# A change to a kernel

A Trainium2 kernel in raw Bass. Each change is traced through the code before it is run; then its result is given, and at the end why.

## The inputs

From the reference program:

~~~python
D_MODEL = 1024
BATCH = 1
SEQ = 256
DEPTH = 2
HEAD_DIM = 64
N_Q_HEADS = 8
N_KV_HEADS = 2
GQA_GROUP = N_Q_HEADS // N_KV_HEADS
ATTN_WIDTH = N_Q_HEADS * HEAD_DIM
KV_WIDTH = N_KV_HEADS * HEAD_DIM
QKV_COLS = ATTN_WIDTH + 2 * KV_WIDTH
CONV_WIDTH = D_MODEL - ATTN_WIDTH
IN_COLS = QKV_COLS + 3 * CONV_WIDTH
D_FF = 2752
BLOCK = 128
WINDOW = 128
N_BUCKETS = 32
MAX_DISTANCE = 128
GRID_W = 64
ROPE_THETA = 10000.0
SHORT_K = 3
HYENA_EMB = 33
HYENA_FILTER_WIDTH = 64
HYENA_MIN_DECAY = math.log(1e-2) / 0.3
HYENA_MAX_DECAY = math.log(1e-2) / 1.5
EPS = 1e-6
NEG_INF = -1e30
N_EVEN = (DEPTH + 1) // 2
N_ODD = DEPTH // 2
N_HEADS = D_MODEL // HEAD_DIM
A_HEADS = N_HEADS // 2
A_BRANCHES = ((128, 1), (512, 4), (2048, 16))
B_HEADS = N_HEADS - A_HEADS
B_Q_RANK = D_MODEL // 4
IDX_HEADS = 8
IDX_DIM = 32
TOPK_MAX = 256
C_HEADS = N_HEADS
C_KV_HEADS = C_HEADS // 8
C_WINDOW = 128
D_FF_2 = 2816
NUM_BUCKETS = 32
MAX_DISTANCE_2 = 2048
N_EVEN_2 = (DEPTH + 1) // 2
def setup_inputs(seed=0):
    out = dict(first_inputs(seed))
    for name, value in second_inputs(seed + 1).items():
        if name != "x":
            out[name + "_2"] = value
    return out
def setup_inputs(seed=0):
    import zlib
    import numpy as np
    out = dict(_drawn_inputs(seed))
    spreads = {}
    factors = {'rel_table': 2.869,
     'a_qk_g': 8.0,
     'a_sink': 8.0,
     'b_conv_b': 5.644,
     'c_qk_g': 8.0,
     'd_conv_b': 3.372,
     'd_f_b1': 3.349,
     'd_f_b2': 3.477,
     'd_f_b3': 3.146,
     'd_f_freq': 4.665,
     'final_g_2': 2.867,
     'hyb_cq_g_2': 4.24,
     'swa_sinks_2': 4.274}
    for name, (base, spread) in spreads.items():
        noise = np.random.default_rng([zlib.crc32(name.encode()), seed]).standard_normal(out[name].shape)
        drawn = base * np.exp(spread * noise) if base else spread * noise
        out[name] = __import__('jax').numpy.asarray(drawn.astype(out[name].dtype))
    for name, factor in factors.items():
        out[name] = (out[name] * factor).astype(out[name].dtype)
    return out
~~~

## The kernel

This version passes the check below. Parts that the changes do not touch are left out, as marked.

~~~python
import math
from contextlib import ExitStack
import numpy as np
import concourse.bass as bass
from concourse import mybir
F32 = mybir.dt.float32
BF16 = mybir.dt.bfloat16
ALU = mybir.AluOpType
ACT = mybir.ActivationFunctionType
AX = mybir.AxisListType
P = 128
D = 1024
# ... lines 13 to 15 left out
NFF = 22
# ... lines 17 to 24 left out
RING = 4
LAND = 2
MODR = 4
AHEAD = 2
# ... lines 29 to 50 left out
STAGES = [("ffn", 66), ("ab", 26), ("ffn", 66), ("ffn", 66), ("cd", 26), ("ffn", 66),
          ("ffn", 66), ("hy", 33), ("ffn", 66), ("ffn", 66), ("sw", 18), ("ffn", 66)]
FIRST = []
_n = 0
for _kind, _blocks in STAGES:
# ... lines 56 to 61 stand in the diff
    return [blocks[cut[s]:cut[s + 1]] for s in range(slots)]
# ... lines 63 to 89 left out
def build(nc, stream, wmod, par, cst, cst0, xT, crow, out):
    scratch = nc.dram_tensor("bias_rows", (4, 16, 512), F32)
    with ExitStack() as ctx:
        def sb(name, shape, dt=F32):
# ... lines 94 to 100 stand in the diff
        condb = sb("condb", [P, D])
# ... lines 102 to 193 left out
            return late_s[0:rows, o - HOT + i:o - HOT + i + (full if w is None else w)]
# ... lines 195 to 200 stand in the diff
        mod_used = sem("mod_used")
        cond_in = sem("cond_in")
        taps_out = sem("taps_out")
        sums_set = sem("sums_set")
        spectrum_ready = sem("spectrum_ready")
        decay_in = sem("decay_in")
        mod_done = sem("mod_done")
        par_in, rest_in, cst_in, cst0_in, x_in = sem("par_in"), sem("rest_in"), sem("cst_in"), sem("cst0_in"), sem("x_in")
        ones_set = sem("ones_set")
        cond_done = sem("cond_done")
        filt_mm, filt_dve, filt_act = sem("filt_mm"), sem("filt_dve"), sem("filt_act")
        rows_ready, rows_saved, bias_in = sem("rows_ready"), sem("rows_saved"), sem("bias_in")
        scaled, sum_ready, rsT_mm, rsT_ready = sem("scaled"), sem("sum_ready"), sem("rsT_mm"), sem("rsT_ready")
        sq_ready, ssq_ready = sem("sq_ready"), sem("ssq_ready")
        affine_ready, h_hi_ready, h_ready = sem("affine_ready"), sem("h_hi_ready"), sem("h_ready")
        gu_ready, silu_done, gated_ready = sem("gu_ready"), sem("silu_done"), sem("gated_ready")
        a_hi_ready, act_ready = sem("a_hi_ready"), sem("act_ready")
        x_updated, acc_done = sem("x_updated"), sem("acc_done")
        proj_mm, proj_evac = sem("proj_mm"), sem("proj_evac")
        mix_mm, mix_dve = sem("mix_mm"), sem("mix_dve")
# ... lines 221 to 233 left out
        ffn_no, proj_no = {}, {}
        nf = np_ = 0
        for i, (kind, _) in enumerate(STAGES):
# ... lines 237 to 243 left out
        for i, (kind, _) in enumerate(STAGES):
# ... lines 245 to 247 left out
        NSTAGE = len(STAGES)
        kinds = [kind for kind, _ in STAGES]
        evac_no = {i: n - (12 if i > kinds.index("cd") else 0) - (8 if i > kinds.index("hy") else 0) for i, n in proj_no.items()}
        STAGE_OF = {kind: i for i, (kind, _) in enumerate(STAGES)}
        AFTER = [FIRST[i] + -(-blocks // 3) for i, (_, blocks) in enumerate(STAGES)]
        ROOT = {}
        for i, (kind, _) in enumerate(STAGES):
# ... lines 255 to 260 left out
        def deferred(n):
            return 6 <= n < NSTAGE
# ... lines 263 to 272 left out
        def _(sp):
            sp.dma_start(condb[:], bass.AP(crow.tensor, 0, [[0, P], [1, D]])).then_inc(cond_in, 16)
            def load_mod(g, k):
# ... lines 276 to 285 stand in the diff
            sp.dma_start(par_s[:, 0:PAR_FIRST], par[:, 0:PAR_FIRST]).then_inc(par_in, 16)
            for k in range(4, KD):
# ... lines 288 to 308 stand in the diff
                        sp.wait_ge(ssq_ready, 3)
                        sp.dma_start(late_s, cst0[:, HOT:CST0_W]).then_inc(decay_in, 16)
            sp.wait_ge(affine_ready, KD * (6 + 1))
            sp.dma_start(out, h).then_inc(out_saved, 16)
            sp.wait_ge(out_saved, 16)
# ... lines 314 to 333 left out
        @block.tensor
# ... lines 335 to 341 stand in the diff
                return mm(o, lhs[1], rhs[0], start=False, stop=stop, skip_group_check=True)
            def weights(t, b, i, j, n=P):
                return [r[:, t % RING, b, i * n + j.start:i * n + j.stop] for r in (ring_hi, ring_lo)]
# ... lines 345 to 390 left out
            def ffn(i):
                f0, t0 = ffn_no[i] * NFF, FIRST[i]
# ... lines 393 to 814 left out
        def _(act):
            fn = nc.scalar.activation
# ... lines 817 to 828 left out
            def filter_squares():
                act.wait_ge(sums_set, 1)
                fn(f_sq, f_sq, ACT.Square).then_inc(filt_act, 1)
            def root(what, t):
                act.wait_ge(recip_ready, 6 if what == "filter" else what[1] + 1 + (what[1] > 4))
                fn(t, t, ACT.Sqrt).then_inc(root_ready, 1)
            def inverse_root(dst, src, scale, step):
# ... lines 836 to 839 left out
                fn(dst, src, ACT.Ln, scale=scale, bias=eps_col[:, 0:1]).then_inc(ln_done, 1)
                inverse_roots.append(step)
                act.wait_ge(ln_done, len(inverse_roots))
                fn(dst, dst, ACT.Exp, scale=-0.5).then_inc(root_ready, 1)
# ... lines 844 to 846 left out
            def squares(n):
                for k in range(KD):
                    act.wait_ge(x_updated if n else x_in, KD * (n - 1) + k + 1 if n else 16)
                    fn(sq[:, k, :], x[:, k, :], ACT.Square).then_inc(sq_ready, 1)
# ... lines 851 to 869 stand in the diff
                if deferred(n):
                    norm_deferred(n)
# ... lines 872 to 883 stand in the diff
                    if n < 6:
                        ins = fn(h_hi[:, k, :], h[:, k, :], ACT.Identity, bias=modT[:, 3 * n, k:k + 1])
                    else:
                        ins = fn(h_hi[:, k, :], h[:, k, :], ACT.Copy)
# ... lines 888 to 901 stand in the diff
                    fn(sig[:, j % 2, :], sig[:, j % 2, :], ACT.Silu).then_inc(silu_done, 1)
                else:
                    act.wait_ge(gu_ready, f * NFF + j + 1)
# ... lines 905 to 915 stand in the diff
                if kind == "cd":
# ... lines 917 to 940 left out
            def pair_out(i, kind, p):
                g, oc = pair_no[i] + p, PAIRS[kind][p][-1]
                act.wait_ge(pair_v, g + 1)
                o = pair_bank(kind, g)
# ... lines 945 to 953 stand in the diff
                    if p < 8:
# ... lines 955 to 1004 stand in the diff
                    act.wait_ge(proj_mm, proj_no[i] + n + 1)
                    fn(proj[:, CHUNKS["cd"][n], :], pw[n % 2][:, 0:S], ACT.Copy).then_inc(proj_evac, 1)
                def base(n):
                    c = CHUNKS["cd"][n] - 6
                    act.wait_ge(proj_mm, proj_no[i] + n + 1)
                    fn(ucv[:, c, :], pw[n % 2][:, 0:S], ACT.Identity, scale=pa("dcw", 12 + c), bias=pa("dcb", c)).then_inc(conv_base, 1)
# ... lines 1011 to 1061 stand in the diff
                    c = CHUNKS["hy"][n]
                    act.wait_ge(proj_mm, proj_no[i] + (n if n < 7 else n - 2) + 1)
                    for tt in range(TT):
                        ins = fn(proj[:, c, tt * P:(tt + 1) * P], hy_bank(n)[:, tt * P:(tt + 1) * P], ACT.Copy, scale=rsT[:, tt:tt + 1])
                    ins.then_inc(val_evac, 1)
                def relu_of(r):
                    w = seen("hy", r // 2)
                    act.wait_ge(idx_scores, r + 1)
# ... lines 1070 to 1142 stand in the diff
                if kind == "hy":
                    mixer_hy(i)
                    continue
# ... lines 1146 to 1163 left out
        def _(dve):
            v = nc.vector
            steps = [0]
# ... lines 1167 to 1222 left out
            def root_of(n):
                dve.wait_ge(ssq_ready, n + 1)
                rsqrt(("norm", n), rs[:], pssq[:, 0:S], 1.0 / D)
            def low_half(n, k):
                dve.wait_ge(h_hi_ready, KD * n + k + 1)
# ... lines 1228 to 1248 stand in the diff
                    norm_deferred(n)
                    return
                if n < 6:
                    dve.wait_ge(mod_done, 3 * n + 2)
# ... lines 1253 to 1262 stand in the diff
                    dve.wait_ge(root_ready, ROOT["norm", 0])
                for k in range(KD + 2):
                    if k < KD:
                        g = ada[:, 0, k:k + 1] if n < 6 else pa("ng2", (n - 6) * KD + k) if n < NSTAGE else pa("fg", k)
                        v.scalar_tensor_tensor(h[:, k, :], x[:, k, :], g, rs[:], ALU.mult, ALU.mult).then_inc(affine_ready, 1)
                    if k >= 2 and n < NSTAGE:
                        c = k - 2
                        dve.wait_ge(h_hi_ready, KD * n + c + 1)
                        if n < 6:
                            ins = v.scalar_tensor_tensor(h_lo[:, c, :], h[:, c, :], modT[:, 3 * n, c:c + 1], h_hi[:, c, :],
                                                         ALU.add, ALU.subtract)
# ... lines 1274 to 1288 stand in the diff
                    done(v.tensor_scalar(ada[:, 2, :], modT[:, 3 * i + 2, :], 1.0 if i % 3 == 1 else 0.5, None, ALU.mult))
                for k in range(KD):
                    if k % 2 == 0 and k < KD - 2:
                        dve.wait_ge(acc_done, 3 * i + k // 2 + 1)
                    elif k == KD - 2:
                        dve.wait_ge(triple_used, AFTER[i])
# ... lines 1295 to 1310 left out
            def ffn(i):
                f0, t0 = ffn_no[i] * NFF, FIRST[i]
                def gated(j):
                    if deferred(i):
                        dve.wait_ge(gu_ready, f0 + j + 1)
# ... lines 1316 to 1318 left out
                    if t0 + j > LAG:
                        dve.wait_ge(triple_used, t0 + j - LAG)
# ... lines 1321 to 1323 left out
                    v.tensor_tensor(a_lo[:, j % (LAG + 1), :], act_in[:, j % 2, :], a_hi[:, j % (LAG + 1), :], ALU.subtract).then_inc(act_ready, 1)
# ... lines 1325 to 1330 left out
                    if i == 2 and j == TAP_AT[-1] + 3:
# ... lines 1332 to 1339 stand in the diff
                gated(NFF - 1)
            def head_norms(i):
# ... lines 1342 to 1348 stand in the diff
# ... lines 1349 to 1383 left out
            def pair_out(i, kind, p):
# ... lines 1385 to 1387 left out
                v.tensor_tensor(o_lo[:, oc, :], acc[:, o:o + S], o_hi[:, oc, :], ALU.subtract).then_inc(pair_o, 1)
            def mixer_sw(i):
                t, n0 = FIRST[i] + 2, proj_no[i]
                def evac(n):
# ... lines 1392 to 1400 left out
                    else:
                        ins = v.tensor_tensor(backwards(c), bank[:, 0:S].rearrange("p (t s) -> p t s", t=TT),
# ... lines 1403 to 1418 stand in the diff
                    if p < 4:
# ... lines 1420 to 1430 stand in the diff
# ... lines 1431 to 1449 left out
                def combine(c):
# ... lines 1451 to 1455 left out
                    v.tensor_tensor(o_lo[:, 4 + c, :], u, o_hi[:, 4 + c, :], ALU.subtract).then_inc(conv_done, 1)
                v.tensor_scalar(rotg[:, 0, :], cs("rot"), pa("cqg", 0), None, ALU.mult)
# ... lines 1458 to 1471 stand in the diff
# ... lines 1472 to 1477 left out
# ... lines 1478 to 1527 stand in the diff
# ... lines 1528 to 1559 left out
# ... lines 1560 to 1573 stand in the diff
                done(ins)
# ... lines 1575 to 1650 stand in the diff
# ... lines 1651 to 1656 left out
# ... lines 1657 to 1690 stand in the diff
# ... lines 1691 to 1697 left out
            for i, (kind, blocks) in enumerate(STAGES):
                norm(i)
                if kind == "ab":
# ... lines 1701 to 1707 stand in the diff
                elif kind == "ab":
                    mixer_ab(i)
                elif kind == "cd":
# ... lines 1711 to 1805 left out
def _stream(a):
    f = np.float32
    blocks = np.zeros((NT, 3, P, D), f)
# ... lines 1809 to 1812 left out
    def ffn(t, w1, w3, w2):
# ... lines 1814 to 1828 left out
    for i, (kind, _) in enumerate(STAGES):
# ... lines 1830 to 1835 left out
        if kind in ("ab", "cd"):
# ... lines 1837 to 1848 left out
            parts = [cols[CHUNKS["hy"]], tiles(a["hyb_w_out_2"][0])]
# ... lines 1850 to 1859 left out
def kernel(**inputs):
# ... lines 1861 to 1865 left out
    arrays = dict(
        stream=_stream(a), wmod=wmod, par=_params(a), cst=cst, cst0=cst0,
# ... lines 1868 to 1877 left out
~~~

## The check

Each version is built for the chip and then run in the instruction-level simulator with its race detector on. The run must end, and the outputs must be finite and agree with the reference within bounds. A version can fail by a data race, a semaphore race, a deadlock, NaN or inf, wrong values, a read of memory that it has not written, or a refusal by the build. The simulator fills memory that was never written with NaN and refuses most reads of bytes that still belong to an earlier tile. The race detector takes semaphore waits and drains, with what follows from them, as order. Queue order serves between TensorE's matmuls and transposes, except in the row-tile case below; on another engine it does not order a compute instruction's write after an earlier compute instruction's read, whatever the distance. It also counts as data races, when nothing orders them, two engines on one PSUM bank and 32-partition quadrant, reads included; two matmuls from different row tiles of one tiling mode into one bank and quadrant; and two Pool instructions in which different Q7 cores both read or both write the same 16 partitions, the cores being counted from each operand's start partition. A wait on an engine's compute instruction covers its earlier compute instructions. Most reads of SBUF or PSUM bytes last written under another tensor's name are refused, padding included.

## Change 1, to the kernel above

~~~diff
--- before.py
+++ after.py
@@ -56,6 +56,32 @@
     FIRST.append(_n)
     _n += -(-_blocks // 3)
 NT = _n
+def split_groups():
+    entry, steps, own, leave = [], {}, {}, {}
+    for i, (kind, blocks) in enumerate(STAGES):
+        f, after = FIRST[i], FIRST[i] + -(-blocks // 3)
+        entry.append([(f + 2, 0), (f + 2, 1)])
+        if kind == "ffn":
+            for j in range(NFF):
+                steps[i, j] = [(f + j + 1, 2)] + ([(f + j + 3, 0), (f + j + 3, 1)] if j < NFF - 1 else [])
+        else:
+            own[i] = [(f + 1, 2), (f + 2, 2)] + [(t, b) for t in range(f + 3, after) for b in range(3) if 3 * (t - f) + b < blocks]
+            leave[i] = [(after, 0), (after, 1), (after + 1, 0), (after + 1, 1), (after, 2)]
+    return entry, steps, own, leave
+ENTRY, STEPS, OWN, LEAVE = split_groups()
+BEGIN = [(0, 0), (0, 1), (1, 0), (1, 1), (0, 2)]
+SPLITS = list(BEGIN)
+for _i, (_kind, _blocks) in enumerate(STAGES):
+    SPLITS += ENTRY[_i]
+    if _kind == "ffn":
+        for _j in range(NFF):
+            SPLITS += STEPS[_i, _j]
+    else:
+        SPLITS += OWN[_i] + LEAVE[_i]
+SPLITS = [(t, b) for t, b in SPLITS if t < NT]
+SPLIT_NO = {s: n + 1 for n, s in enumerate(SPLITS)}
+DOWN_NO = {t: n for n, t in enumerate(sorted(t for t, b in SPLITS if b == 2))}
+DOWN_TRIPLES = sorted(DOWN_NO)
 def spread(first, last, slots):
     blocks = [(g, k) for g in range(first, last) for k in range(KD)]
     cut = [len(blocks) * s // slots for s in range(slots + 1)]
@@ -94,7 +120,8 @@
             return ctx.enter_context(nc.sbuf_tensor(name, shape, dt))
         def sem(name):
             return ctx.enter_context(nc.semaphore(name))
-        land = sb("land", [P, LAND, 3, D])
+        land = sb("land", [P, LAND, 2, D])
+        land_d = sb("land_d", [P, LAND, D])
         ring_hi = sb("ring_hi", [P, RING, 3, D], BF16)
         ring_lo = sb("ring_lo", [P, RING, 3, D], BF16)
         modw = sb("modw", [P, MODR, D])
@@ -195,6 +222,7 @@
         accv = acc[:].rearrange("p (k s) -> p k s", s=S)
         inv_bank = (acc[:, 1536:1536 + S], pw[0][:, 0:S], pw[1][:, 0:S], pw[2][:, 0:S])
         land_load = [sem(f"land_load{i}") for i in range(LAND)]
+        down_load = [sem(f"down_load{i}") for i in range(LAND)]
         hi_ready, lo_ready = sem("hi_ready"), sem("lo_ready")
         triple_used = sem("triple_used")
         mod_load = [sem(f"mod_load{i}") for i in range(MODR)]
@@ -276,10 +304,19 @@
                 if g * KD + k >= MODR:
                     sp.wait_ge(mod_used, g * KD + (k - MODR + 1))
                 sp.dma_start(modw[:, k % MODR, :], wmod[g, k]).then_inc(mod_load[k % MODR], 16)
-            def load_triple(t, slot):
+            def load_pair(t):
+                if t >= NT:
+                    return
                 if t >= LAND:
-                    sp.wait_ge(lo_ready, t * 3 - 3 * (LAND - 1))
-                sp.dma_start(land[:, slot].rearrange("p b n -> p (b n)"), stream[t]).then_inc(land_load[slot], 16)
+                    sp.wait_ge(lo_ready, SPLIT_NO[t - LAND, 1])
+                sp.dma_start(land[:, t % LAND].rearrange("p b n -> p (b n)"), stream[t, :, 0:2 * D]).then_inc(land_load[t % LAND], 16)
+            def load_down(t):
+                if t not in DOWN_NO:
+                    return
+                n = DOWN_NO[t]
+                if n >= LAND:
+                    sp.wait_ge(lo_ready, SPLIT_NO[DOWN_TRIPLES[n - LAND], 2])
+                sp.dma_start(land_d[:, n % LAND], stream[t, :, 2 * D:3 * D]).then_inc(down_load[n % LAND], 16)
             for k in range(4):
                 load_mod(0, k)
             sp.dma_start(x[:], xT).then_inc(x_in, 16)
@@ -288,21 +325,24 @@
                 load_mod(0, k)
             for k in range(4):
                 load_mod(1, k)
-            load_triple(0, 0)
+            load_pair(0)
             for k in range(4, KD):
                 load_mod(1, k)
-            load_triple(1, 1)
+            load_pair(1)
+            load_down(0)
             sp.dma_start(par_s[:, PAR_FIRST:PAR_W], par[:, PAR_FIRST:PAR_W]).then_inc(rest_in, 16)
             sp.dma_start(oh_s[0:33, :], cst0[0:33, 0:HOT]).then_inc(cst0_in, 16)
             for i, (kind, blocks) in enumerate(STAGES):
                 mods = MOD_AT[i] if i in MOD_AT else []
-                for n, t in enumerate(range(FIRST[i] + AHEAD, AFTER[i] + AHEAD)):
+                for n, t in enumerate(range(FIRST[i], AFTER[i])):
                     if n == 1 and i in MOD_AT and i and STAGES[i - 1][0] != "ffn":
                         sp.wait_ge(triple_used, FIRST[i])
                     for g, k in mods[n] if n < len(mods) else []:
                         load_mod(g, k)
-                    if t < NT:
-                        load_triple(t, t % LAND)
+                    if t == 0:
+                        load_pair(2)
+                    load_down(t + 1)
+                    load_pair(t + 3)
                     if i == 0 and n == 1:
                         sp.dma_start(cst_s[:], cst).then_inc(cst_in, 16)
                     if i == 2 and n == 0:
@@ -335,7 +375,7 @@
         def _(pe):
             mm = nc.tensor.matmul
             def await_triple(t, blocks=3):
-                pe.wait_ge(lo_ready, 3 * t + blocks)
+                pe.wait_ge(lo_ready, SPLIT_NO[t, blocks - 1])
             def product(o, lhs, rhs, start, stop):
                 mm(o, lhs[0], rhs[0], start=start, stop=False, skip_group_check=True)
                 mm(o, lhs[0], rhs[1], start=False, stop=False, skip_group_check=True)
@@ -851,19 +891,17 @@
             def norm_deferred(n):
                 kind = STAGES[n][0]
                 warm(ACT.Sqrt)
-                late = STAGES[n - 1][0] == "ffn"
-                if late:
-                    split_high(AFTER[n - 1] - 1 + AHEAD, blocks=(0, 1))
                 for k in range(KD):
                     act.wait_ge(x_updated, KD * (n - 1) + k + 1)
                     fn(h_hi[:, k, :], x[:, k, :], ACT.Copy, scale=pa("ng2", (n - 6) * KD + k)).then_inc(h_hi_ready, 1)
                     if k % 2:
                         for q in (k - 1, k):
                             fn(sq[:, q, :], x[:, q, :], ACT.Square).then_inc(sq_ready, 1)
-                if late:
-                    split_high(AFTER[n - 1] - 1 + AHEAD, blocks=(2,))
-                if kind in ("ffn", "hy"):
-                    split_high(FIRST[n] + AHEAD)
+                split_high(ENTRY[n])
+                if kind == "ffn":
+                    split_high(STEPS[n, 0])
+                if kind == "hy":
+                    split_high(OWN[n][0:2])
                 root(("norm", n), rs[:])
                 warm({"ffn": ACT.Silu, "hy": ACT.Ln, "sw": ACT.Exp}[kind])
             def norm(n):
@@ -872,12 +910,9 @@
                     return
                 if n:
                     warm(ACT.Sqrt)
-                    late = STAGES[n - 1][0] == "ffn"
-                    if late:
-                        split_high(AFTER[n - 1] - 1 + AHEAD, blocks=(0, 1))
                     squares(n)
-                    if late:
-                        split_high(AFTER[n - 1] - 1 + AHEAD, blocks=(2,))
+                    if n < NSTAGE:
+                        split_high(ENTRY[n])
                     root(("norm", n), rs[:])
                 for k in range(KD if n < NSTAGE else 0):
                     act.wait_ge(affine_ready, KD * n + k + 1)
@@ -888,14 +923,27 @@
                     ins.then_inc(h_hi_ready, 1)
                 if n < NSTAGE and STAGES[n][0] in ("ffn", "sw"):
                     warm(ACT.Silu if STAGES[n][0] == "ffn" else ACT.Exp)
-            def split_high(t, blocks=range(3)):
-                if t >= NT:
-                    return
-                act.wait_ge(land_load[t % LAND], 16 * (t // LAND + 1))
-                if t >= RING:
-                    act.wait_ge(triple_used, t - RING + 1)
-                for b in blocks:
-                    fn(ring_hi[:, t % RING, b, :], land[:, t % LAND, b, :], ACT.Copy).then_inc(hi_ready, 1)
+            high = [0]
+            def split_high(group):
+                for t, b in group:
+                    if t >= NT:
+                        continue
+                    assert SPLITS[high[0]] == (t, b), (SPLITS[high[0]], t, b)
+                    high[0] += 1
+                    if b < 2:
+                        act.wait_ge(land_load[t % LAND], 16 * (t // LAND + 1))
+                    else:
+                        act.wait_ge(down_load[DOWN_NO[t] % LAND], 16 * (DOWN_NO[t] // LAND + 1))
+                    if t >= RING:
+                        old = max(i for i in range(NSTAGE) if FIRST[i] <= t - RING)
+                        if kinds[old] == "ffn" and b < 2:
+                            act.wait_ge(gu_ready, ffn_no[old] * NFF + t - RING - FIRST[old] + 1)
+                        else:
+                            act.wait_ge(triple_used, t - RING + 1)
+                    fn(ring_hi[:, t % RING, b, :], land[:, t % LAND, b, :] if b < 2 else land_d[:, DOWN_NO[t] % LAND, :],
+                       ACT.Copy).then_inc(hi_ready, 1)
+            def own_high(i, t, blocks=range(3)):
+                split_high([(t, b) for b in blocks if (t, b) in OWN[i]])
             def silu(f, j):
                 if deferred(i):
                     act.wait_ge(scaled, (f - 4) * NFF + j + 1)
@@ -905,11 +953,11 @@
                     fn(sig[:, j % 2, :], pw[j % (LAG + 1)][:, 0:S], ACT.Silu).then_inc(silu_done, 1)
                 act.wait_ge(gated_ready, f * NFF + j + 1)
                 fn(a_hi[:, j % (LAG + 1), :], act_in[:, j % 2, :], ACT.Copy).then_inc(a_hi_ready, 1)
-                if j < NFF - 1 and (j or not deferred(i)):
-                    split_high(FIRST[i] + j + AHEAD)
+                if j or not deferred(i):
+                    split_high(STEPS[i, j])
             squares(0)
             root(("norm", 0), rs[:])
-            split_high(0)
+            split_high(BEGIN[0:2])
             def pair_exp(i, kind, p):
                 sinks, g = PAIRS[kind][p][4], pair_no[i] + p
                 act.wait_ge(pair_b, g + 1)
@@ -945,9 +993,9 @@
                 fn(o_hi[:, oc, :], acc[:, o:o + S], ACT.Copy).then_inc(pair_oh, 1)
             def mixer_sw(i):
                 t = FIRST[i] + 2
-                split_high(t)
-                split_high(t + 1)
-                split_high(t + 2)
+                split_high(OWN[i][0:2])
+                own_high(i, t + 1)
+                own_high(i, t + 2)
                 for p in range(11):
                     if p >= 3:
                         pair_out(i, "sw", p - 3)
@@ -955,50 +1003,51 @@
                         pair_exp(i, "sw", p)
                     if 1 <= p <= 8:
                         pair_copy(i, "sw", p - 1)
-                    if p < 6:
-                        split_high(t + 3 + p // 3, blocks=(p % 3,))
-                split_high(t + 5)
+                    if p < 5:
+                        split_high([(OWN[i][8:11] + LEAVE[i][0:2])[p]])
+                split_high(LEAVE[i][2:])
             def mixer_ab(i):
                 t = FIRST[i] + 2
                 def evac(n):
                     act.wait_ge(proj_mm, proj_no[i] + n + 1)
                     fn(proj[:, CHUNKS["ab"][n], :], pw[n % 2][:, 0:S], ACT.Copy).then_inc(proj_evac, 1)
                 for n in range(7):
-                    if n % 3 == 0:
-                        split_high(t + n // 3)
+                    if n == 0:
+                        split_high(OWN[i][0:2])
+                    elif n % 3 == 0:
+                        own_high(i, t + n // 3)
                     evac(n)
                 inverse_root(sqh[:, 0:5, :], accv[:, 0:5, :], 1.0 / HD, 1)
                 evac(7)
                 for n in range(8, 11):
                     evac(n)
-                    split_high(t + 3, blocks=(n - 8,))
+                    own_high(i, t + 3, blocks=(n - 8,))
                 pair_exp(i, "ab", 0)
                 evac(11)
                 evac(12)
-                split_high(t + 4, blocks=(0,))
+                own_high(i, t + 4, blocks=(0,))
                 pair_exp(i, "ab", 1)
                 evac(13)
                 evac(14)
-                split_high(t + 4, blocks=(1, 2))
+                own_high(i, t + 4, blocks=(1, 2))
                 pair_copy(i, "ab", 0)
                 pair_exp(i, "ab", 2)
                 evac(15)
                 evac(16)
-                split_high(t + 5, blocks=(0,))
+                own_high(i, t + 5, blocks=(0,))
                 pair_out(i, "ab", 0)
                 pair_copy(i, "ab", 1)
                 pair_exp(i, "ab", 3)
                 evac(17)
-                split_high(t + 5, blocks=(1, 2))
+                own_high(i, t + 5, blocks=(1, 2))
                 pair_out(i, "ab", 1)
                 pair_copy(i, "ab", 2)
-                split_high(t + 6, blocks=(0,))
+                own_high(i, t + 6, blocks=(0,))
                 pair_out(i, "ab", 2)
                 pair_copy(i, "ab", 3)
-                split_high(t + 6, blocks=(1, 2))
+                own_high(i, t + 6, blocks=(1, 2))
                 pair_out(i, "ab", 3)
-                split_high(t + 7)
-                split_high(t + 8)
+                split_high(LEAVE[i])
             def mixer_cd(i):
                 t = FIRST[i] + 2
                 def evac(n):
@@ -1011,51 +1060,51 @@
                 def copy_z(h):
                     act.wait_ge(zt_mm, h + 1)
                     fn(ztok[:, :, h * S:(h + 1) * S], acc[:, 1536:2048].rearrange("p (t c) -> p t c", t=TT), ACT.Copy).then_inc(zt_copied, 1)
-                split_high(t)
+                split_high(OWN[i][0:2])
                 for n in range(3):
                     evac(n)
                 root("filter", norm_c)
-                split_high(t + 1)
+                own_high(i, t + 1)
                 for n in range(3, 6):
                     evac(n)
-                split_high(t + 2)
+                own_high(i, t + 2)
                 inverse_root(sqh[:, 0:5, :], accv[:, 0:5, :], 1.0 / HD, 2)
                 for n in range(6, 11):
                     base(n)
                     if n > 6:
-                        split_high(t + 3 + (n - 7) // 3, blocks=((n - 7) % 3,))
+                        own_high(i, t + 3 + (n - 7) // 3, blocks=((n - 7) % 3,))
                 pair_exp(i, "cd", 0)
                 base(11)
-                split_high(t + 4, blocks=(1,))
+                own_high(i, t + 4, blocks=(1,))
                 base(12)
-                split_high(t + 4, blocks=(2,))
+                own_high(i, t + 4, blocks=(2,))
                 pair_exp(i, "cd", 1)
                 base(13)
-                split_high(t + 5, blocks=(0,))
+                own_high(i, t + 5, blocks=(0,))
                 copy_z(0)
                 base(14)
-                split_high(t + 5, blocks=(1,))
+                own_high(i, t + 5, blocks=(1,))
                 pair_copy(i, "cd", 0)
                 pair_exp(i, "cd", 2)
                 base(15)
-                split_high(t + 5, blocks=(2,))
+                own_high(i, t + 5, blocks=(2,))
                 copy_z(1)
                 base(16)
                 pair_out(i, "cd", 0)
-                split_high(t + 6, blocks=(0,))
+                own_high(i, t + 6, blocks=(0,))
                 pair_copy(i, "cd", 1)
                 pair_exp(i, "cd", 3)
                 base(17)
-                split_high(t + 6, blocks=(1,))
+                own_high(i, t + 6, blocks=(1,))
                 pair_out(i, "cd", 1)
                 pair_copy(i, "cd", 2)
-                split_high(t + 6, blocks=(2,))
+                own_high(i, t + 6, blocks=(2,))
                 pair_out(i, "cd", 2)
-                split_high(t + 7, blocks=(0,))
+                split_high(LEAVE[i][0:1])
                 pair_copy(i, "cd", 3)
-                split_high(t + 7, blocks=(1, 2))
+                split_high(LEAVE[i][1:3])
                 pair_out(i, "cd", 3)
-                split_high(t + 8)
+                split_high(LEAVE[i][3:])
             def mixer_hy(i):
                 t = FIRST[i]
                 def value(n):
@@ -1070,73 +1119,72 @@
                     if r >= 2:
                         act.wait_ge(relu_used, r - 1)
                     fn(relu[:, r % 2, :, 0:w], acc[:].rearrange("p (b s) -> p b s", b=4)[:, :, 0:w], ACT.Relu).then_inc(relu_done, 1)
-                split_high(t + 3)
+                own_high(i, t + 3)
                 inverse_root(cqr[:], pw[2][:, 0:S], 1.0 / 256, 0)
                 act.wait_ge(rsT_ready, 1)
                 value(5)
-                split_high(t + 4)
+                own_high(i, t + 4)
                 act.wait_ge(idx_mm, 1)
                 fn(proj[:, 12:14, :].rearrange("p c s -> p (c s)"), pw[2][:], ACT.Copy)
                 for tt in range(TT):
                     ins = fn(widx[:, tt, :], pssq[:, tt * 8:(tt + 1) * 8], ACT.Copy, scale=rsI[:, tt:tt + 1])
                 ins.then_inc(qidx_ready, 1)
-                split_high(t + 5, blocks=(0, 1))
+                own_high(i, t + 5, blocks=(0, 1))
                 relu_of(0)
-                split_high(t + 5, blocks=(2,))
+                own_high(i, t + 5, blocks=(2,))
                 relu_of(1)
                 value(10)
-                split_high(t + 6, blocks=(0,))
+                own_high(i, t + 6, blocks=(0,))
                 relu_of(2)
-                split_high(t + 6, blocks=(1,))
+                own_high(i, t + 6, blocks=(1,))
                 relu_of(3)
-                split_high(t + 6, blocks=(2,))
+                own_high(i, t + 6, blocks=(2,))
                 pair_exp(i, "hy", 0)
                 value(13)
-                split_high(t + 7, blocks=(0,))
+                own_high(i, t + 7, blocks=(0,))
                 pair_exp(i, "hy", 1)
                 value(16)
-                split_high(t + 7, blocks=(1,))
+                own_high(i, t + 7, blocks=(1,))
                 pair_copy(i, "hy", 0)
-                split_high(t + 7, blocks=(2,))
+                own_high(i, t + 7, blocks=(2,))
                 pair_exp(i, "hy", 2)
                 value(18)
-                split_high(t + 8, blocks=(0,))
+                own_high(i, t + 8, blocks=(0,))
                 pair_out(i, "hy", 0)
                 pair_copy(i, "hy", 1)
                 pair_exp(i, "hy", 3)
                 value(20)
-                split_high(t + 8, blocks=(1,))
+                own_high(i, t + 8, blocks=(1,))
                 pair_out(i, "hy", 1)
                 pair_copy(i, "hy", 2)
-                split_high(t + 8, blocks=(2,))
+                own_high(i, t + 8, blocks=(2,))
                 pair_exp(i, "hy", 4)
                 value(22)
                 pair_out(i, "hy", 2)
                 pair_copy(i, "hy", 3)
-                split_high(t + 9, blocks=(0,))
+                own_high(i, t + 9, blocks=(0,))
                 pair_exp(i, "hy", 5)
                 pair_out(i, "hy", 3)
                 pair_copy(i, "hy", 4)
-                split_high(t + 9, blocks=(1, 2))
+                own_high(i, t + 9, blocks=(1, 2))
                 pair_exp(i, "hy", 6)
                 value(24)
                 pair_out(i, "hy", 4)
                 pair_copy(i, "hy", 5)
-                split_high(t + 10, blocks=(0,))
+                own_high(i, t + 10, blocks=(0,))
                 pair_exp(i, "hy", 7)
                 pair_out(i, "hy", 5)
                 pair_copy(i, "hy", 6)
-                split_high(t + 10, blocks=(1,))
+                own_high(i, t + 10, blocks=(1,))
                 pair_out(i, "hy", 6)
                 pair_copy(i, "hy", 7)
-                split_high(t + 10, blocks=(2,))
+                own_high(i, t + 10, blocks=(2,))
                 pair_out(i, "hy", 7)
-                split_high(t + 11)
-                split_high(t + 12)
+                split_high(LEAVE[i])
             for i, (kind, blocks) in enumerate(STAGES):
                 norm(i)
                 if i == 0:
-                    split_high(1)
+                    split_high(BEGIN[2:] + ENTRY[0])
                 if kind == "cd":
                     mixer_cd(i)
                     continue
@@ -1228,21 +1276,18 @@
                 v.scalar_tensor_tensor(h_lo[:, k, :], x[:, k, :], pa("ng2", (n - 6) * KD + k), h_hi[:, k, :],
                                        ALU.mult, ALU.subtract).then_inc(h_ready, 1)
             def norm_deferred(n):
-                kind, late = STAGES[n][0], STAGES[n - 1][0] == "ffn"
-                if late:
-                    split_low(AFTER[n - 1] - 1 + AHEAD, blocks=(0,))
+                kind = STAGES[n][0]
                 dve.wait_ge(sq_ready, KD * n + KD)
                 done(v.tensor_tensor(sq[:, 0:4, :], sq[:, 0:4, :], sq[:, 4:8, :], ALU.add))
                 done(v.tensor_tensor(sq[:, 0:2, :], sq[:, 0:2, :], sq[:, 2:4, :], ALU.add))
                 v.tensor_tensor(sq[:, 0, :], sq[:, 0, :], sq[:, 1, :], ALU.add).then_inc(sum_ready, 1)
-                if late:
-                    split_low(AFTER[n - 1] - 1 + AHEAD, blocks=(1, 2))
-                if kind in ("ffn", "hy"):
-                    split_low(FIRST[n] + AHEAD, blocks=(0,))
+                split_low(ENTRY[n])
                 dve.wait_ge(ssq_ready, n + 1)
                 reciprocal(rs[:], pssq[:, 0:S], 1.0 / D)
-                if kind in ("ffn", "hy"):
-                    split_low(FIRST[n] + AHEAD, blocks=(1, 2))
+                if kind == "ffn":
+                    split_low(STEPS[n, 0])
+                if kind == "hy":
+                    split_low(OWN[n][0:2])
                 dve.wait_ge(root_ready, ROOT["norm", n])
             def norm(n):
                 if deferred(n):
@@ -1253,10 +1298,9 @@
                     done(v.scalar_tensor_tensor(ada[:, 0, :], modT[:, 3 * n + 1, :], 1.0, pa("ng1", n * KD, KD), ALU.add, ALU.mult))
                 if n == 0:
                     dve.wait_ge(x_in, 16)
-                    split_low(0)
-                late = n and STAGES[n - 1][0] == "ffn"
-                if late:
-                    split_low(AFTER[n - 1] - 1 + AHEAD, blocks=(0,))
+                    split_low(BEGIN[0:2])
+                if 0 < n < NSTAGE:
+                    split_low(ENTRY[n][0:1])
                 if n:
                     root_of(n)
                 else:
@@ -1274,15 +1318,20 @@
                         else:
                             ins = v.tensor_tensor(h_lo[:, c, :], h[:, c, :], h_hi[:, c, :], ALU.subtract)
                         ins.then_inc(h_ready, 1)
-                if late:
-                    split_low(AFTER[n - 1] - 1 + AHEAD, blocks=(1, 2))
-            def split_low(t, blocks=range(3)):
-                if t >= NT:
-                    return
-                for b in blocks:
-                    dve.wait_ge(hi_ready, 3 * t + b + 1)
-                    v.tensor_tensor(ring_lo[:, t % RING, b, :], land[:, t % LAND, b, :], ring_hi[:, t % RING, b, :],
-                                    ALU.subtract).then_inc(lo_ready, 1)
+                if 0 < n < NSTAGE:
+                    split_low(ENTRY[n][1:])
+            low = [0]
+            def split_low(group):
+                for t, b in group:
+                    if t >= NT:
+                        continue
+                    assert SPLITS[low[0]] == (t, b), (SPLITS[low[0]], t, b)
+                    low[0] += 1
+                    dve.wait_ge(hi_ready, SPLIT_NO[t, b])
+                    v.tensor_tensor(ring_lo[:, t % RING, b, :], land[:, t % LAND, b, :] if b < 2 else land_d[:, DOWN_NO[t] % LAND, :],
+                                    ring_hi[:, t % RING, b, :], ALU.subtract).then_inc(lo_ready, 1)
+            def own_low(i, t, blocks=range(3)):
+                split_low([(t, b) for b in blocks if (t, b) in OWN[i]])
             def residual(i):
                 if i < 6:
                     dve.wait_ge(mod_done, 3 * i + 3)
@@ -1332,8 +1381,8 @@
                         filter_squares()
                     if j < NFF - 1:
                         mods(i, j)
-                        if j or not deferred(i):
-                            split_low(t0 + j + AHEAD)
+                    if j or not deferred(i):
+                        split_low(STEPS[i, j])
                 gated(0)
                 for j in range(1, NFF - 1):
                     gated(j)
@@ -1342,7 +1391,7 @@
                 dve.wait_ge(proj_evac, proj_no[i] + 5)
                 v.tensor_tensor(sqh[:, 0:5, :], proj[:, 0:5, :], proj[:, 0:5, :], ALU.mult).then_inc(mix_dve, 1)
                 r = sqh[:, 0:5, :]
-                split_low(FIRST[i] + 3)
+                own_low(i, FIRST[i] + 3)
                 dve.wait_ge(root_ready, ROOT["ab"])
                 for c in range(4):
                     v.scalar_tensor_tensor(backwards(18 + c), proj[:, c, :].rearrange("p (t s) -> p t s", t=TT), pa("aqg", 0),
@@ -1403,16 +1452,15 @@
                                               rs[:].rearrange("p (t s) -> p t s", t=TT), ALU.mult)
                     ins.then_inc(proj_evac, 1)
                 evac(0)
-                split_low(t, blocks=(0,))
                 for n in range(2, 6):
+                    split_low(OWN[i][n - 2:n - 1])
                     evac(n)
-                    split_low(t + (n - 1) // 3, blocks=((n - 1) % 3,))
                 dve.wait_ge(rsT_mm, 2)
                 v.tensor_copy(rsT[:], pssq[:, 0:TT]).then_inc(rsT_ready, 1)
                 dve.wait_ge(rsT_ready, 2)
                 evac(1)
-                split_low(t + 1, blocks=(2,))
-                later = [(t + 2, (0, 1)), (t + 2, (2,)), (t + 3, (0, 1)), (t + 3, (2,)), (t + 4, (0,)), (t + 4, (1,)), (t + 4, (2,))]
+                split_low(OWN[i][4:5])
+                later = [OWN[i][5:7], OWN[i][7:8], OWN[i][8:10], OWN[i][10:11], LEAVE[i][0:1], LEAVE[i][1:2]]
                 for p in range(11):
                     if 1 <= p <= 8:
                         pair_normal(i, "sw", p - 1)
@@ -1420,11 +1468,11 @@
                         evac(6 + p)
                     if p < 8:
                         pair_bias(i, "sw", p)
-                    if p < 7:
-                        split_low(later[p][0], blocks=later[p][1])
+                    if p < 6:
+                        split_low(later[p])
                     if p >= 3:
                         pair_out(i, "sw", p - 3)
-                split_low(t + 5)
+                split_low(LEAVE[i][2:])
             def mixer_cd(i):
                 t = FIRST[i] + 2
                 def taps(n):
@@ -1458,14 +1506,14 @@
                 v.tensor_scalar(rotg[:, 1, :], cs("rot"), pa("cqg", 1), None, ALU.mult).then_inc(rotg_set, 1)
                 filter_norm()
                 filter_spectrum()
-                split_low(t)
-                split_low(t + 1)
+                split_low(OWN[i][0:2])
+                own_low(i, t + 1)
                 dve.wait_ge(proj_evac, evac_no[i] + 5)
                 v.tensor_tensor(sqh[:, 0:5, :], proj[:, 0:5, :], proj[:, 0:5, :], ALU.mult).then_inc(mix_dve, 1)
                 v.scalar_tensor_tensor(rope_c[:, 0:4, :], proj[:, 0:4, :], pa("cqg", 0),
                                        cs("cos").unsqueeze(1).to_broadcast([P, 4, S]), ALU.mult, ALU.mult)
                 v.scalar_tensor_tensor(rope_c[:, 4, :], proj[:, 4, :], pa("cqg", 1), cs("cos"), ALU.mult, ALU.mult)
-                split_low(t + 2)
+                own_low(i, t + 2)
                 dve.wait_ge(mix_mm, 3)
                 for c in (0, 2):
                     src = acc[:, 1536:2048] if c == 0 else pw[2][:]
@@ -1478,50 +1526,50 @@
                 taps(6)
                 taps(7)
                 gate(0)
-                split_low(t + 3, blocks=(0,))
+                own_low(i, t + 3, blocks=(0,))
                 taps(8)
-                split_low(t + 3, blocks=(1,))
+                own_low(i, t + 3, blocks=(1,))
                 taps(9)
                 gate(1)
-                split_low(t + 3, blocks=(2,))
+                own_low(i, t + 3, blocks=(2,))
                 taps(10)
-                split_low(t + 4, blocks=(0,))
+                own_low(i, t + 4, blocks=(0,))
                 pair_bias(i, "cd", 0)
                 taps(11)
                 gate(2)
-                split_low(t + 4, blocks=(1,))
+                own_low(i, t + 4, blocks=(1,))
                 taps(12)
-                split_low(t + 4, blocks=(2,))
+                own_low(i, t + 4, blocks=(2,))
                 pair_normal(i, "cd", 0)
                 pair_bias(i, "cd", 1)
                 taps(13)
                 gate(3)
-                split_low(t + 5, blocks=(0,))
+                own_low(i, t + 5, blocks=(0,))
                 taps(14)
-                split_low(t + 5, blocks=(1,))
+                own_low(i, t + 5, blocks=(1,))
                 pair_normal(i, "cd", 1)
                 pair_bias(i, "cd", 2)
                 taps(15)
-                split_low(t + 5, blocks=(2,))
+                own_low(i, t + 5, blocks=(2,))
                 taps(16)
-                split_low(t + 6, blocks=(0,))
+                own_low(i, t + 6, blocks=(0,))
                 pair_out(i, "cd", 0)
                 pair_normal(i, "cd", 2)
                 pair_bias(i, "cd", 3)
                 taps(17)
-                split_low(t + 6, blocks=(1,))
+                own_low(i, t + 6, blocks=(1,))
                 pair_out(i, "cd", 1)
-                split_low(t + 6, blocks=(2,))
+                own_low(i, t + 6, blocks=(2,))
                 pair_normal(i, "cd", 3)
                 filtered(0)
-                split_low(t + 7, blocks=(0,))
+                split_low(LEAVE[i][0:1])
                 pair_out(i, "cd", 2)
                 filtered(1)
                 pair_out(i, "cd", 3)
-                split_low(t + 7, blocks=(1, 2))
+                split_low(LEAVE[i][1:3])
                 for c in range(4):
                     combine(c)
-                split_low(t + 8)
+                split_low(LEAVE[i][3:])
             def mixer_hy(i):
                 t = FIRST[i]
                 def evac(n):
@@ -1560,14 +1608,14 @@
                 evac(2)
                 v.tensor_copy(anti_b[:], cs("anti"))
                 done(v.tensor_copy(msk[:].rearrange("p t s -> p (t s)"), cs("causal")))
-                split_low(t + 3, blocks=(0,))
+                own_low(i, t + 3, blocks=(0,))
                 evac(3)
-                split_low(t + 3, blocks=(1,))
+                own_low(i, t + 3, blocks=(1,))
                 evac(4)
                 dve.wait_ge(rsT_mm, 1)
                 done(v.tensor_copy(rsT[:], pssq[:, 0:TT]))
                 v.tensor_scalar(rsI[:], rsT[:], IDX_SCALE, None, ALU.mult).then_inc(rsT_ready, 1)
-                split_low(t + 3, blocks=(2,))
+                own_low(i, t + 3, blocks=(2,))
                 dve.wait_ge(root_ready, ROOT["hy"])
                 for k in range(2):
                     ins = v.scalar_tensor_tensor(sqh[:, k, :], proj[:, 12 + k, :], pa("hcq", k), cqr[:], ALU.mult, ALU.mult)
@@ -1575,76 +1623,75 @@
                 done(v.tensor_copy(cq_hi[:], sqh[:, 0:2, :]))
                 v.tensor_tensor(cq_lo[:], sqh[:, 0:2, :], cq_hi[:], ALU.subtract).then_inc(cq_ready, 1)
                 evac(6)
-                split_low(t + 4)
+                own_low(i, t + 4)
                 dve.wait_ge(wqb_mm, 1)
                 for c in range(4):
                     ins = v.tensor_copy(backwards_qb(c), accv[:, c, :].rearrange("p (t s) -> p t s", t=TT))
                 ins.then_inc(qb_ready, 1)
-                split_low(t + 5, blocks=(0,))
+                own_low(i, t + 5, blocks=(0,))
                 gather(0)
                 evac(9)
-                split_low(t + 5, blocks=(1,))
+                own_low(i, t + 5, blocks=(1,))
                 gather(1)
-                split_low(t + 5, blocks=(2,))
+                own_low(i, t + 5, blocks=(2,))
                 evac(11)
                 gather(2)
                 evac(12)
-                split_low(t + 6, blocks=(0,))
+                own_low(i, t + 6, blocks=(0,))
                 gather(3)
                 pair_bias(i, "hy", 0)
                 take_eight()
-                split_low(t + 6, blocks=(1,))
+                own_low(i, t + 6, blocks=(1,))
                 pair_normal(i, "hy", 0)
                 evac(14)
                 take_eight()
-                split_low(t + 6, blocks=(2,))
+                own_low(i, t + 6, blocks=(2,))
                 pair_bias(i, "hy", 1)
                 take_eight()
                 evac(15)
                 pair_normal(i, "hy", 1)
                 take_eight()
-                split_low(t + 7, blocks=(0,))
+                own_low(i, t + 7, blocks=(0,))
                 pair_bias(i, "hy", 2)
                 evac(17)
-                split_low(t + 7, blocks=(1,))
+                own_low(i, t + 7, blocks=(1,))
                 pair_normal(i, "hy", 2)
                 take_eight()
                 pair_out(i, "hy", 0)
-                split_low(t + 7, blocks=(2,))
+                own_low(i, t + 7, blocks=(2,))
                 pair_bias(i, "hy", 3)
                 evac(19)
                 take_eight()
-                split_low(t + 8, blocks=(0,))
+                own_low(i, t + 8, blocks=(0,))
                 pair_normal(i, "hy", 3)
                 pair_out(i, "hy", 1)
                 take_eight()
                 take_eight()
                 v.tensor_scalar(mskb[:], msk[:], 0.5 * TAKEN, 8 * NEG, ALU.is_gt, ALU.mult).then_inc(mask_ready, 1)
-                split_low(t + 8, blocks=(1,))
+                own_low(i, t + 8, blocks=(1,))
                 evac(21)
                 pair_bias(i, "hy", 4)
-                split_low(t + 8, blocks=(2,))
+                own_low(i, t + 8, blocks=(2,))
                 pair_out(i, "hy", 2)
                 pair_normal(i, "hy", 4)
-                split_low(t + 9, blocks=(0,))
+                own_low(i, t + 9, blocks=(0,))
                 pair_bias(i, "hy", 5)
                 evac(23)
                 pair_out(i, "hy", 3)
                 pair_normal(i, "hy", 5)
-                split_low(t + 9, blocks=(1, 2))
+                own_low(i, t + 9, blocks=(1, 2))
                 pair_bias(i, "hy", 6)
                 pair_out(i, "hy", 4)
-                split_low(t + 10, blocks=(0,))
+                own_low(i, t + 10, blocks=(0,))
                 pair_normal(i, "hy", 6)
                 pair_bias(i, "hy", 7)
                 pair_out(i, "hy", 5)
-                split_low(t + 10, blocks=(1,))
+                own_low(i, t + 10, blocks=(1,))
                 pair_normal(i, "hy", 7)
                 pair_out(i, "hy", 6)
-                split_low(t + 10, blocks=(2,))
+                own_low(i, t + 10, blocks=(2,))
                 pair_out(i, "hy", 7)
-                split_low(t + 11)
-                split_low(t + 12)
+                split_low(LEAVE[i])
             def gate_conv(i, c):
                 z, u = zc[:, c, :], sq[:, 4 + c, :]
                 dve.wait_ge(proj_evac, proj_no[i] + 9 + 3 * c)
@@ -1657,34 +1704,33 @@
                 v.tensor_tensor(o_lo[:, 4 + c, :], u, o_hi[:, 4 + c, :], ALU.subtract).then_inc(conv_done, 1)
             def mixer_ab(i):
                 t = FIRST[i] + 2
-                split_low(t)
+                split_low(OWN[i][0:2])
                 head_norms(i).then_inc(qk_ready, 1)
-                split_low(t + 2)
+                own_low(i, t + 2)
                 pair_bias(i, "ab", 0)
                 gate_conv(i, 0)
                 pair_normal(i, "ab", 0)
-                split_low(t + 3, blocks=(0, 1))
+                own_low(i, t + 3, blocks=(0, 1))
                 pair_bias(i, "ab", 1)
-                split_low(t + 3, blocks=(2,))
+                own_low(i, t + 3, blocks=(2,))
                 gate_conv(i, 1)
                 pair_normal(i, "ab", 1)
-                split_low(t + 4, blocks=(0,))
+                own_low(i, t + 4, blocks=(0,))
                 pair_bias(i, "ab", 2)
-                split_low(t + 4, blocks=(1, 2))
+                own_low(i, t + 4, blocks=(1, 2))
                 pair_normal(i, "ab", 2)
                 pair_out(i, "ab", 0)
                 gate_conv(i, 2)
                 pair_bias(i, "ab", 3)
-                split_low(t + 5, blocks=(0, 1))
+                own_low(i, t + 5, blocks=(0, 1))
                 pair_normal(i, "ab", 3)
                 pair_out(i, "ab", 1)
-                split_low(t + 5, blocks=(2,))
+                own_low(i, t + 5, blocks=(2,))
                 gate_conv(i, 3)
                 pair_out(i, "ab", 2)
-                split_low(t + 6)
+                own_low(i, t + 6)
                 pair_out(i, "ab", 3)
-                split_low(t + 7)
-                split_low(t + 8)
+                split_low(LEAVE[i])
             dve.wait_ge(cond_done, 1)
             for g in range(MOD0):
                 for k in range(KD):
@@ -1701,7 +1747,7 @@
                     sinks()
                 if kind == "ffn":
                     if i == 0:
-                        split_low(1)
+                        split_low(BEGIN[2:] + ENTRY[0])
                     ffn(i)
                 elif kind == "sw":
                     mixer_sw(i)
~~~

### Trace

1. Hunks in order.
- `split_groups`, `SPLITS`, `SPLIT_NO`, `DOWN_NO`: a new global order of (triple, block) splits.
- `land` shrinks to [P,2,2,D] and `land_d` [P,2,D] is added; new semaphores `down_load[0..1]`.
- SP: `load_triple` becomes `load_pair` and `load_down`; iteration t issues `load_down(t + 1)` and `load_pair(t + 3)`.
- PE: `await_triple` waits on `SPLIT_NO[t, blocks - 1]`.
- ACT: `norm_deferred`, `norm`, `split_high`, `own_high`, `silu`, start-up and the four mixers are regrouped. Ring waits use `gu_ready` for blocks 0 and 1 over an old ffn triple, otherwise `triple_used`.
- DVE: the same regrouping of `split_low`, `own_low` and the mixers.

2. Space and shapes. Per partition, `land` was 2·3·1024·4 = 24576 B. Now it is 16384 + 8192 = 24576 B, so growth is zero. `stream[t]` filled a [P, 3D] view before, so the slices `0:2*D` and `2*D:3*D` give [P,2D] and [P,D], matching their destinations. ACT and DVE read `land_d` in SBUF as fp32, which is legal, and `load_down` writes it first.

3. Is the split list complete and consistent? Stage 0 has f=0: BEGIN gives (0,0),(0,1),(1,0),(1,1),(0,2), and ENTRY gives (2,0),(2,1). Step 0 gives (1,2),(3,0),(3,1); step 20 gives (21,2),(23,0),(23,1); step 21 gives (22,2). Stage 1 (ab) has f=22, after=31: ENTRY is (24,0),(24,1), OWN is (23,2),(24,2),(25,0)…(30,1), LEAVE is (31,0),(31,1),(32,0),(32,1),(31,2). The next ffn starts with (33,0),(33,1),(32,2). Every block 0 and 1 appears once. Block (30,2) is absent, being beyond 26 blocks. A PE call `await_triple(30)` with the default would find no key; those callers are left out, so nothing rests on it.

4. Landing reuse. `load_pair(t)` waits for `lo_ready` at `SPLIT_NO[t - LAND, 1]`. DVE's low half follows `hi_ready` of the same block, so both readers of the slot are finished. For `land_d`, `SPLIT_NO[DOWN_TRIPLES[n - LAND], 2]` does the same. Each slot's semaphore has one DMA in flight, with thresholds 16·(n//2+1). No race is seen.

5. Ring reuse in ffn. Block (f+j+3,0) overwrites triple f+j−1. The wait is `gu_ready` ≥ ffn_no·22+j, already reached at step j, and it covers gate and up reads if blocks 0 and 1 feed only those, as the names say. (f+j+1,2) waits for `triple_used` ≥ f+j−2, covering the down product of j−3. DVE inherits this through `hi_ready`.

6. Can start-up hang, now that ENTRY[0] = (2,0),(2,1) precedes step 0? SP issues `mods[0]` before `load_pair(2)`. `load_mod(2,k)` for k≤3 needs `mod_used` ≤ 16, supplied by groups 0 and 1. A slot of more than 4 blocks would be needed to block it; `MOD_AT` is left out, and nothing printed shows such a slot. `load_pair(2)` itself needs only lo (0,1).

7. Mixer sw, f..f+5, after=f+6. ACT's p=3 and p=4 split (after,0),(after,1) with `triple_used` ≥ f+3, the old place and value. The rest, `LEAVE[i][2:]`, comes after the loop, so after every `pair_out`. DVE's slices OWN[0..4], [5:7], [7:8], [8:10], [10:11], LEAVE[0], [1] follow list order. This closes.

8. Mixers ab and hy: `split_high(LEAVE[i])` follows the last `pair_out` on ACT, and `split_low(LEAVE[i])` follows it on DVE. Their waits on late output-projection triples come once the head outputs are copied.

9. Mixer cd, 26 blocks, f..f+8, after=f+9. ACT's tail is `split_high(LEAVE[i][0:1])`, `pair_copy(i, "cd", 3)`, `split_high(LEAVE[i][1:3])`, `pair_out(i, "cd", 3)`, `split_high(LEAVE[i][3:])`. LEAVE is (f+9,0), (f+9,1), (f+10,0), (f+10,1), (f+9,2), so the middle slice is (f+9,1) and (f+10,0). The old code split (f+9,1) and (f+9,2) there.
- (f+9,1): t−RING = f+5 lies in cd, so `act.wait_ge(triple_used, f+6)`. Triple f+5 holds blocks 15..17, the last projections.
- (f+10,0): t−RING = f+6 lies in cd, so `kinds[old] == "ffn"` is false and `act.wait_ge(triple_used, f+7)` runs. The old code made this wait only in `split_high(t + 8)`, after `pair_out(i, "cd", 3)`.

10. Can PE release triple f+6 before ACT's `pair_out(3)`? Chunks 0..17 (`evac` and `base` run n = 0..17) take blocks 0..17. Triple f+6 is blocks 18, 19, 20, which belong to the eight output-projection blocks. The result of D=1024 rows by S=256 columns takes 8·256 fp32 = 2048 columns, all four banks of `acc`; `accv` has that layout and `residual` gates on `acc_done` in chunk pairs. The other banks are `pw` (three) and `pssq`.

11. `pair_out` reads `acc[:, o:o + S]` into `o_hi[:, oc, :]`, so pair 3's head output still sits in `acc` while ACT is stopped. If a block is one input chunk against all output columns, its products must write pair 3's bank, which is not yet evacuated. If a block is one output chunk, it needs every o chunk, pair 3's included. Either layout needs `pair_oh` for pair 3, incremented only by the instruction behind ACT's wait. The PE body is left out, but the two layouts lead to the same dependence.

12. Is there another way out through DVE? Its `pair_out(i, "cd", 3)` forms `o_lo` from `o_hi`, hence after ACT's copy. Its `split_low(LEAVE[i][1:3])` and the `combine(c)` calls, which write o chunks 4..7, stand behind that. The Trainium skill's GPSIMD and PSUM pages call the ScalarE queue strict FIFO, so ACT cannot reach `pair_out` past the unmet wait.

13. Weighing. Landing, ring and list order hold. The cd tail gives a cycle: ACT waits for `triple_used` ≥ f+7, PE waits for pair 3's output to leave `acc`, and that copy is queued behind ACT's wait. It depends on no timing. The forecast is a hang in stage 4. The hidden PE callers leave a small chance of an earlier or different result.

Verdict before the run: it deadlocks (chance of passing: 5 in 100).

### Result

The version deadlocked.

~~~text
DeadlockException: Deadlock detected!
simulate(): machine quiescent with 19 timeline(s) still parked — deadlock:
  core 0 I-1198: parked on SemWait { wait: SyncWait { sync_type: semaphore, id: 163, ant_name: Some("conv_done"), wait_mode: sem_ge_imm, wait_value: Some(8), wait_reg: None }, receive_overhead_ns: 8 }
  core 0 I-19980: parked on SemWait { wait: SyncWait { sync_type: semaphore, id: 106, ant_name: Some("triple_used"), wait_mode: sem_ge_imm, wait_value: Some(82), wait_reg: None }, receive_overhead_ns: 8 }
  core 0 I-23737: parked on SemWait { wait: SyncWait { sync_type: semaphore, id: 161, ant_name: Some("pair_oh"), wait_mode: sem_ge_imm, wait_value: Some(8), wait_reg: None }, receive_overhead_ns: 7 }
[cut]
~~~

## Trying a fix

Step 9 found it: `triple_used` 82 is f+7 with f=75, for (85,0) in `LEAVE[i][1:3]`. `pair_oh` 8 is cd pair 3; `conv_done` 8 needs `combine`. Step 12's DVE slice must move too: (85,0) belongs behind `pair_out` and `combine`.

~~~diff
--- before.py
+++ after.py
@@ -1103,7 +1103,7 @@
                 split_high(LEAVE[i][0:1])
                 pair_copy(i, "cd", 3)
-                split_high(LEAVE[i][1:3])
+                split_high(LEAVE[i][1:2])
                 pair_out(i, "cd", 3)
-                split_high(LEAVE[i][3:])
+                split_high(LEAVE[i][2:])
             def mixer_hy(i):
                 t = FIRST[i]
@@ -1567,8 +1567,8 @@
                 filtered(1)
                 pair_out(i, "cd", 3)
-                split_low(LEAVE[i][1:3])
+                split_low(LEAVE[i][1:2])
                 for c in range(4):
                     combine(c)
-                split_low(LEAVE[i][3:])
+                split_low(LEAVE[i][2:])
             def mixer_hy(i):
                 t = FIRST[i]
~~~

Before pair 3's copy ACT now waits only for `triple_used` 81, and DVE reaches all `combine` calls with only (84,1) split, as in the version that passed. The list order, counts and space stay the same. The ab, hy and sw tails already place (after+1,0) behind the last `pair_out`. The risk left is a fault in stages 5 to 11, which the stopped run never finished, or a race in the hidden PE code. Chance of passing: 88 in 100.

The patched version passed the check.

The run confirms that the deadlock is gone and that stages 5 to 11 show no other fault in the check; the patched version was not run on a chip. Whose wait `conv_done` 8 is rests on left-out lines, and neither half was run alone. The patch cures the fault, keeping the new list order; it gives up only the early (85,0). "with only (84,1) split, as in the version that passed" is false: that version split (84,2) there too.

## Why change 1 failed

The rule comes from the code: on an in-order queue, a wait must not precede work that its own release depends on. Before the change, cd split only blocks of triple f+9 in its tail and left f+10 until after `pair_out` on ACT and `combine` on DVE; the change moved (f+10,0) ahead of both. A chip would hang too; the Trainium skill's page on debugging hangs lists unsatisfiable semaphore waits as a cause.

The trace in hindsight. The forecast was right. Step 9 decided it, and steps 10 and 11 rested on left-out PE lines. Step 13's "PE waits for pair 3's output to leave `acc`" is not among the printed lines, which are cut; the `pair_oh` ≥ 8 wait is likely DVE's. Step 12 rightly placed DVE's `split_low(LEAVE[i][1:3])` and `combine(c)` behind its `pair_out(i, "cd", 3)`, but did not name the second ring, through `hi_ready` of (85,0) before `combine`. It also cited one page wrongly: of the two that it names, the PSUM page is the source for the strict FIFO of the ScalarE queue. The result settles the doubt whether TensorE could release triple 81 first: it could not. The patched version keeps the landing, ring and start-up code of steps 4 to 6 and the mixers of steps 7 and 8, so those closures agree with a run.

To carry over. When ring refills are regrouped into a new order, compute for each moved block the release value that it awaits, and check on every in-order engine that no work queued behind it, such as `pair_out` or `combine`, is needed for that release.
